# A change to a kernel

A Trainium2 kernel in Tile. Each change is traced through the code before it is run; then its result is given, and at the end why.

## The inputs

From the reference program:

~~~python
D_MODEL = 1024
BATCH = 1
SEQ = 1024
DEPTH = 1
GRID_W = 64
N_Q_HEADS = 8
N_KV_HEADS = 2
HEAD_DIM = 64
ATTN_WIDTH = N_Q_HEADS * HEAD_DIM
KV_WIDTH = N_KV_HEADS * HEAD_DIM
Q_BLOCK = 128
ROPE_THETA = 10000.0
DN_HEADS = 8
DN_HEAD_DIM = 64
DN_WIDTH = DN_HEADS * DN_HEAD_DIM
CONV_WIDTH = 5
CHUNK = 64
N_BRANCHES = 2
N_EXPERTS = 16
CAPACITY_FACTOR = 2
D_EXPERT = 1024
EPS = 1e-6
IN_SPLITS = (ATTN_WIDTH, KV_WIDTH, KV_WIDTH, DN_WIDTH, DN_WIDTH, DN_WIDTH, DN_WIDTH, 2 * DN_HEADS, 2 * DN_HEADS, N_BRANCHES * D_MODEL)
D_IN = sum(IN_SPLITS)
kernel_name = "hybrid_gqa_gdn_ec_moe_block"
_drawn_inputs = setup_inputs
def setup_inputs(seed: int = 0) -> dict:
    key = jax.random.key(seed)
    ks = jax.random.split(key, 24)
    f32 = jnp.float32
    def nrm(k, shape, fan_in):
        return jax.random.normal(k, shape, f32) * (fan_in ** -0.5)
    def gain(k, shape):
        return 1.0 + 0.02 * jax.random.normal(k, shape, f32)
    dt = jnp.exp(jax.random.uniform(ks[11], (DEPTH, 2, DN_HEADS), f32, np.log(1e-3), np.log(1e-1)))
    return {
        'x': jax.random.normal(ks[0], (BATCH, SEQ, D_MODEL), f32),
        'c': jax.random.normal(ks[1], (BATCH, D_MODEL), f32),
        'w_ada': nrm(ks[2], (DEPTH, D_MODEL, 6 * D_MODEL), D_MODEL),
        'b_ada': 0.01 * jax.random.normal(ks[3], (DEPTH, 6 * D_MODEL), f32),
        'norm1_w': gain(ks[4], (DEPTH, D_MODEL)),
        'w_in': nrm(ks[5], (DEPTH, D_MODEL, D_IN), D_MODEL),
        'q_norm_w': gain(ks[6], (DEPTH, HEAD_DIM)),
        'k_norm_w': gain(ks[7], (DEPTH, HEAD_DIM)),
        'conv_w': nrm(ks[8], (DEPTH, CONV_WIDTH, 3 * DN_WIDTH), CONV_WIDTH),
        'a_log': jnp.log(jax.random.uniform(ks[9], (DEPTH, 2, DN_HEADS), f32, 1.0, 16.0)),
        'dt_bias': dt + jnp.log(-jnp.expm1(-dt)),
        'dn_norm_w': gain(ks[10], (DEPTH, DN_HEAD_DIM)),
        'w_attn_up': nrm(ks[12], (DEPTH, ATTN_WIDTH, D_MODEL), ATTN_WIDTH),
        'w_dn_up': nrm(ks[13], (DEPTH, DN_WIDTH, D_MODEL), DN_WIDTH),
        'w_o': nrm(ks[14], (DEPTH, D_MODEL, D_MODEL), D_MODEL),
        'norm2_w': gain(ks[15], (DEPTH, D_MODEL)),
        'w_router': nrm(ks[16], (DEPTH, D_MODEL, N_EXPERTS), D_MODEL),
        'w_gate': nrm(ks[17], (DEPTH, N_EXPERTS, D_MODEL, D_EXPERT), D_MODEL),
        'w_up': nrm(ks[18], (DEPTH, N_EXPERTS, D_MODEL, D_EXPERT), D_MODEL),
        'w_down': nrm(ks[19], (DEPTH, N_EXPERTS, D_EXPERT, D_MODEL), D_EXPERT),
    }
def setup_inputs(seed=0):
    import zlib
    import numpy as np
    out = dict(_drawn_inputs(seed))
    spreads = {}
    factors = {'b_ada': 3.378,
     'norm1_w': 3.487,
     'q_norm_w': 8.0,
     'k_norm_w': 8.0,
     'dn_norm_w': 5.019,
     'norm2_w': 2.842}
    for name, (base, spread) in spreads.items():
        noise = np.random.default_rng([zlib.crc32(name.encode()), seed]).standard_normal(out[name].shape)
        drawn = base * np.exp(spread * noise) if base else spread * noise
        out[name] = __import__('jax').numpy.asarray(drawn.astype(out[name].dtype))
    for name, factor in factors.items():
        out[name] = (out[name] * factor).astype(out[name].dtype)
    return out
~~~

## The kernel

This version passes the check below. Parts that the changes do not touch are left out, as marked.

~~~python
from contextlib import ExitStack
import numpy as np
import concourse.bass as bass
import concourse.tile as tile
from concourse import mybir
F = mybir.dt.float32
R = mybir.dt.float32r
I32 = mybir.dt.int32
U32 = mybir.dt.uint32
BF = mybir.dt.bfloat16
AF = mybir.ActivationFunctionType
OP = mybir.AluOpType
AX = mybir.AxisListType
PSUM = bass.MemoryType.PSUM
DRAM = bass.MemoryType.DRAM
D = 1024
S = 1024
NT = 8
C_Q, C_K, C_V, C_DQ, C_DK, C_DV, C_DZ, C_BA, C_G = 0, 512, 640, 768, 1280, 1792, 2304, 2816, 2848
EPS = 1e-6
NEXP = 16
CAP = 128
INV = 8
NGA = 5
QKV = 0, 2, 4
DLY = 3
# ... lines 27 to 33 stand in the diff
PLACE = {4: (0, 0), 5: (0, 64), 6: (1, 0), 7: (0, 0)}
JOINS = 5, 7
RING = ['wraw', 'wraw', 'wh', 'wh', 'wl', 'g7', 'g8', 'g3', 'g4', 'g5', 'g6', 'g17', 'g18', 'g12', 'g11', 'g9', 'g10', 'g13', 'e0', 'e1', 'e2', 'hTh4', 'hTh5', 'g1', 'g2', 'g14', 'g15', 'wl', 'g16', 'hTl5', 'g0']
SETS = [('hTh0', 'hTl0'), ('hTh1', 'hTl1'), ('hTh2', 'hTl2'), ('hTh3', 'hTl3')]
EARLY = {1: 4, 2: 3, 5: 4}
FIRST = ((C_BA, 32), (C_DK, 128), (C_DV, 128))
# ... lines 40 to 42 left out
    same = (a // 64) == (b // 64)
# ... lines 44 to 72 left out
class K:
# ... lines 74 to 77 left out
    def pool(self, st, name, bufs=1, space=None, side=None):
        kw = dict(name=name, bufs=bufs)
        if space is not None:
            kw["space"] = space
        if side is not None:
            kw["side"] = side
        if space is not DRAM:
            kw["reuse_waits"] = "tile"
        return st.enter_context(self.tc.tile_pool(**kw))
# ... lines 87 to 97 left out
        for _ in range(3):
# ... lines 99 to 114 left out
    def split(self, pool, src, shape, tag, bufs=None):
        nc = self.nc
        hi = pool.tile(shape, R, name=tag + "h", tag=tag + "h", bufs=bufs)
        lo = pool.tile(shape, R, name=tag + "l", tag=tag + "l", bufs=bufs)
# ... lines 119 to 123 left out
    def setup(self):
# ... lines 125 to 133 left out
        self.ones = cp.tile([128, 128], F, name="ones")
        nc.vector.memset(self.ones, 1.0)
        self.one = cp.tile([128, 1], R, name="one")
        nc.scalar.copy(self.one, self.ones[:, 0:1])
        i = self.i
        rows = cp.tile([128, 128], F, name="rows")
# ... lines 140 to 146 left out
        self.rows = rows
    def start(self):
        nc, i = self.nc, self.i
        with ExitStack() as st:
            pp = self.pa
            xp = self.pool(st, "xload", bufs=3)
            wp = self.pool(st, "adaw", bufs=3)
# ... lines 154 to 160 left out
            for k in range(8):
                wt = wp.tile([128, 2, 8, 128], F, name="wt", bufs=3)
                for s in range(2):
                    c0 = s * D + k * 128
# ... lines 165 to 172 left out
            prow = pp.tile([128, 128], F, name="tr", bufs=2)
# ... lines 174 to 177 left out
            cs = self.cp.tile([128, 8], F, name="cs")
# ... lines 179 to 197 left out
                    pt = pp.tile([128, 4, 128], F, name="tr", bufs=2)
# ... lines 199 to 201 left out
            pj = [self.pair(), self.pair(), [pp.tile([128, 512], F, name="dn", bufs=2) for _ in range(2)]]
            self.hTh, self.hTl = [], []
            def mods(k):
                wt = wts[k]
                acc = wp.tile([128, 2, 128], F, name="acc", bufs=2)
                nc.vector.tensor_scalar(acc, wt[:, :, 0], cs[:, 0:1], None, op0=OP.mult)
                for kk in range(1, 7):
                    nc.vector.scalar_tensor_tensor(acc, wt[:, :, kk], cs[:, kk:kk + 1], acc, op0=OP.mult, op1=OP.add)
                pm = pp.tile([128, 2], F, name="tr", bufs=2)
                for s in range(2):
                    nc.tensor.matmul(pm[:, s:s + 1], wt[:, s, 7], cs[:, 7:8], start=True, stop=False,
                                     skip_group_check=True)
                    nc.tensor.matmul(pm[:, s:s + 1], acc[:, s], self.ones[:, 0:1], start=False, stop=True,
                                     skip_group_check=True)
                mod = sp.tile([128, 2], F, name="mod", bufs=8)
                nc.vector.tensor_add(mod, pm, colt[:, 16 + k:32:8])
                g1 = sp.tile([128, 1], F, name="g1", bufs=8)
                nc.vector.scalar_tensor_tensor(g1, mod[:, 1:2], 1.0, colt[:, 8 + k:9 + k], op0=OP.add, op1=OP.mult)
                return mod, g1
            m = [mods(k) for k in range(2)]
            for k in range(8):
                mod, g1 = m[k]
                hi = self.hp.tile([128, S], R, name=f"hTh{k}")
                lo = self.hp.tile([128, S], R, name=f"hTl{k}")
                nc.scalar.activation(hi, xt[:, k], AF.Identity, bias=mod[:, 0:1], scale=g1)
                h = xp.tile([128, S], F, name="x", bufs=8)
                nc.scalar.activation(h, xt[:, k], AF.Identity, bias=mod[:, 0:1], scale=g1)
                nc.vector.tensor_sub(lo, h, hi.bitcast(F))
                self.hTh.append(hi)
                self.hTl.append(lo)
                if k + 2 < 8:
                    m.append(mods(k + 2))
                for (wh, wl, n), ps in zip(first, pj):
                    self.proj_k(ps, wh, wl, n, k)
            return pj
    def proj_load(self, col, n=128, pool=None, queue=None):
        nc = self.nc
        pool = pool or self.wp
        raw = pool.tile([128, 8, n], F, name="wraw", bufs=2)
        (queue or nc.gpsimd).dma_start(raw[:, :, :n], self.i["w_in"][0, :, col:col + n].rearrange("(k p) c -> p k c", p=128))
        wh = pool.tile([128, 8, n], R, name="wh", bufs=2)
# ... lines 243 to 248 stand in the diff
            for q in range(2):
                self.nc.tensor.matmul(ps[q][:n], w[:, k, :n], x[k][:, q * 512:(q + 1) * 512],
                                      start=(k == 0 and w is wh and x is self.hTh), stop=(k == 7 and w is wl))
    def proj_ahead(self, col):
        self.ahead[col] = self.proj_load(col)
    def proj(self, col, n=128):
        wh, wl = self.ahead.pop(col, None) or self.proj_load(col, n)
        ps = self.pair()
        for k in range(8):
            self.proj_k(ps, wh, wl, n, k)
        return ps
    def dn_group(self, kind, p, ps=None):
        nc, sp = self.nc, self.ap
        col = {"q": C_DQ, "k": C_DK, "v": C_DV}[kind] + p * 128
        g = {"q": 0, "k": 4, "v": 8}[kind] + p
        ps = ps or self.proj(col)
# ... lines 265 to 271 left out
        for t in range(1, 5):
            nc.vector.scalar_tensor_tensor(y, xc[:, t:t + S], w(t), y, op0=OP.mult, op1=OP.add)
        th = sp.tile([128, S], F, name="th", bufs=1)
        nc.scalar.activation(th, y, AF.Tanh, scale=0.5)
        nc.vector.scalar_tensor_tensor(y, th, 1.0, y, op0=OP.add, op1=OP.mult)
        if kind != "v":
            yv = y.rearrange("p (n x c) -> p n x c", x=2, c=64)
            kv = self.kq[p].rearrange("p (n x) s c -> p n x s c", x=2)
            for x in range(2):
                pos = x if kind == "k" else 1 - x
                nc.scalar.copy(kv[:, :, x, pos, :], yv[:, :, x, :])
# ... lines 283 to 286 left out
            pt = self.pa.tile([128, 4, 128], F, name="tr", bufs=2)
# ... lines 288 to 308 left out
        if kind == "k":
# ... lines 310 to 312 left out
            vs = sp.tile([128, 16], F, name="vs", bufs=4)
            nc.vector.scalar_tensor_tensor(vs, r, 0.5, sk, op0=OP.mult, op1=OP.mult)
            self.vs[p] = vs
    def dn_gates(self, ps):
# ... lines 317 to 320 left out
        pt = self.pa.tile([128, NT, 32], F, name="tr", bufs=2)
# ... lines 322 to 354 left out
        gs = self.fp.tile([128, 2, NT, 2, 8], R, name="gs", tag="y", bufs=2)
# ... lines 356 to 360 left out
        eg = sp.tile([128, NT, 2, 16], F, name="eg", tag="sq", bufs=1)
# ... lines 362 to 365 left out
            pe = self.pa.tile([128, NT, 2, 8], F, name="tr", bufs=2)
# ... lines 367 to 370 left out
            pg = self.pa.tile([128, NT, 2, 4], F, name="tr", bufs=2)
# ... lines 372 to 377 left out
        pd = self.pa.tile([128, NT, 2, 8], F, name="tr", bufs=2)
# ... lines 379 to 386 left out
        for d, turn in ((0, lambda a: a), (1, rev1)):
            nc.scalar.copy(gls[:, :, d * 4:d * 4 + 4], turn(gl[:, :, d * 4:d * 4 + 4]))
        egs = self.ab.tile([128, 2, 16, 8], F, name="egs")
        ev = eg.rearrange("p j x e -> p (j x) e")
        for x in range(2):
            for s in range(2):
                lo, hi = (slice(64 * y, 64 * y + 64) for y in ((x + s) % 2, (1 - x + s) % 2))
                nc.scalar.copy(egs[lo, s, x::2, :], ev[lo, x::2, 0:8])
                nc.scalar.copy(egs[hi, s, x::2, :], rev1(ev[hi, 1 - x::2, 8:16]))
        self.egs, self.gls, self.dk = egs, gls, dk
    def dn_scalars(self):
# ... lines 398 to 411 left out
        for x in range(2):
            rows = slice(64 * x, 64 * x + 64)
# ... lines 414 to 426 left out
    def dn_tile(self, j):
        nc, sp = self.nc, self.ap
        pgs = [self.pa.tile([128, 2, 4, 64], F, name="dn", bufs=2) for _ in range(2)]
        for h in range(8):
            p, hp = divmod(h, 2)
            hb = 64 * hp
            for x in range(2):
                kk = self.kq[p][hb:hb + 64, 2 * j + x, x, :]
                qq = self.kq[p][hb:hb + 64, 2 * j + x, 1 - x, :]
                for s, rhs in enumerate((kk, qq)):
                    nc.tensor.matmul(pgs[hp][64 * x:64 * x + 64, s, p, :], kk, rhs, start=True, stop=True,
                                     skip_group_check=True)
        nat = lambda t: t.rearrange("p (q e c) -> p e q c", e=2, c=64)
        for d in range(2):
            inc = (self.LE, self.GE)[d][:, None, 0:64].to_broadcast([128, 8, 64])
            pD = self.pa.tile([128, 512], F, name="tr", bufs=2)
# ... lines 443 to 449 left out
            at = sp.tile([128, 512], F, name="at", bufs=2)
# ... lines 451 to 457 left out
            for x in range(2):
                n = 2 * j + x
                rows = lambda b, e: nn[64 * x + 32 * b:64 * x + 32 * b + 32].rearrange(
# ... lines 461 to 468 left out
    def dn_invert(self, pool, parts):
        nc = self.nc
        nbs, ws, tmps = self.nb, [], []
        for d in range(2):
# ... lines 473 to 477 left out
            ws.append(w)
            tmps.append(pool.tile([128, 2, 32, 32], F, name=f"wtmp{d}"))
        total, cost = sum(q * (32 - q) + 60 for q in range(1, 32)), 0
        for q in range(1, 32):
            sub = []
            with self.tc.manual_schedule(engines={mybir.EngineType.DVE}):
                for d, (nb, w, tmp) in enumerate(zip(nbs, ws, tmps)):
                    j = 32 - q if d == 0 else q - 1
                    rows = slice(0, j) if d == 0 else slice(j + 1, 32)
                    cols = slice(j, 32) if d == 0 else slice(0, j + 1)
                    shp = [128, 2, rows.stop - rows.start, cols.stop - cols.start]
                    t = tmp[:, :, rows, cols]
                    nc.vector.tensor_mul(t, nb[:, :, rows, j:j + 1].to_broadcast(shp),
                                         w[:, :, j:j + 1, cols].to_broadcast(shp))
                    sub.append((w[:, :, rows, cols], t))
# ... lines 493 to 495 left out
            if cost >= total / parts:
                cost -= total / parts
                yield
        for d in range(2):
            nc.sync.dma_start(self.w_d[d], ws[d].rearrange("p b s c -> p (b s c)"))
            nc.scalar.copy(tmps[d][:, 0], ws[d][:, d].rearrange("p s c -> p c s"))
            nc.scalar.dma_start(self.wt_d[d], tmps[d][:, 0].rearrange("p c s -> p (c s)"))
# ... lines 503 to 509 stand in the diff
        self.pt = self.misc.tile([128, 8, 32], F, name="pt")
        t = u("g2", (128, 2, 8, 64), name="W")
        self.W = [t[:, x] for x in range(2)]
        nc.gpsimd.memset(t, 0.0)
        self.Ot = [u(f"g{3 + k}", (128, 2, 512), name="O") for k in range(4)]
        self.kv = [u(f"g{7 + k}", (128, 2, 512), name="kv") for k in range(2)]
        self.sa = u("g9", (128, 2, 8, 64), name="sa")
        self.kqs = [u(f"g{10 + d}", (128, 2, 4, 128), name="kqs") for d in range(2)]
        t = [u(f"g{12 + k}", (128, 2, 8, 64), name="st") for k in range(4)]
        self.X, self.tq, self.mw2 = t[0][:, 0], t[0][:, 1], t[1][:, 0].rearrange("p h c -> p (h c)")
        self.va, self.vb, self.sg = t[1][:, 1], t[2][:, 0], t[2][:, 1]
# ... lines 521 to 527 stand in the diff
    def scan_load(self, t):
        nc = self.nc
        w = self.W[t % 2]
        nf, at, kv = self.nf, self.sa[:, t % 2], self.kv[t % 2]
        kq, quads = [], []
        ns = (t, 15 - t)
        for d, n in enumerate(ns):
            x = n % 2
            src = self.w_d[d].rearrange("(n h) (b s c) -> n b s h c", h=8, b=2, s=32)
            nsrc = self.n_d[d, n].rearrange("h s c -> s h c")
            for b in range(2):
                nc.sync.dma_start(w[64 * x + 32 * b:64 * x + 32 * b + 32, :, b * 32:b * 32 + 32], src[n, b])
            f, o = slice(64 * x + 32 * d, 64 * x + 32 * d + 32), slice(64 * x + 32 - 32 * d, 64 * x + 64 - 32 * d)
            nc.sync.dma_start(nf[f], nsrc)
            nc.sync.dma_start(self.wt[f], self.wt_d[d].rearrange("(n h) (c s) -> n c h s", h=8, s=32)[n])
            quads.append((f, o, slice(32 * d, 32 * d + 32), slice(32 - 32 * d, 64 - 32 * d)))
        for d, n in enumerate(ns):
            r = slice(64 * (n % 2), 64 * (n % 2) + 64)
            k = self.kqs[d][:, t % 2]
            nc.sync.dma_start(k, self.kq_d[n])
            kq.append(k)
            nc.sync.dma_start(kv[r], self.kv_d[n // 2, r])
            nc.sync.dma_start(at[r].rearrange("p h c -> p (h c)"), self.a_d[d, n // 2, r])
        return w, at, kv, kq, nf, quads
    def scan_merge(self, ops):
        nc = self.nc
        w, nf, quads = ops[0], ops[4], ops[5]
        wt, pt = self.wt, self.pt
        pq = self.pa.tile([128, 8, 32], F, name="tr", bufs=2)
        for h in range(8):
            for f, o, cf, co in quads:
                nc.tensor.matmul(pq[o, h], nf[f, h], wt[f, h], start=True, stop=True, skip_group_check=True)
        for f, o, cf, co in quads:
            nc.scalar.activation(pt[o], pq[o], AF.Copy, scale=-1.0)
        yield
        pr = self.pa.tile([128, 8, 32], F, name="tr", bufs=2)
        for h in range(8):
            for f, o, cf, co in quads:
                nc.tensor.matmul(pr[f, h], pt[o, h], w[o, h, co], start=True, stop=True, skip_group_check=True)
        for f, o, cf, co in quads:
            nc.scalar.copy(w[f, :, co], pr[f])
    def scan_step(self, t, ops):
        nc = self.nc
        w, at, kv, kq = ops[:4]
        ns = (t, 15 - t)
        rs = [slice(64 * (n % 2), 64 * (n % 2) + 64) for n in ns]
        os = [slice(64 - 64 * (n % 2), 128 - 64 * (n % 2)) for n in ns]
        x = self.X
# ... lines 576 to 585 stand in the diff
        nc.vector.tensor_mul(tq, pk[1], eg(1))
        ot = self.O(min(t, 15 - t))
        if t > 7:
            nc.vector.tensor_add(tq, tq, ot)
        yield
        pv = self.pa.tile([128, 8, 64], F, name="dn", bufs=2)
        for h in range(8):
            for r in rs:
                nc.tensor.matmul(pv[r, h], w[r, h], x[r, h], start=True, stop=True, skip_group_check=True)
        va = self.va
        vb = self.vb
        bs = lambda s: self.bs[:, t, s, :].unsqueeze(2).to_broadcast([128, 8, 64])
# ... lines 598 to 600 left out
        yield
        if t < 15:
            sg = self.sg
            nc.vector.tensor_mul(sg, self.Sc, self.gls[:, t].unsqueeze(2).to_broadcast([128, 8, 64]))
            pu = [self.pa.tile([128, 4, 64], F, name=n, bufs=2) for n in ("dn", "tr")]
            for h in range(8):
                hr = slice(64 * (h % 2), 64 * (h % 2) + 64)
                for d, r in enumerate(rs):
                    nc.tensor.matmul(pu[d][hr, h // 2], kv[r, 0, h * 64:h * 64 + 64], vb[r, h],
# ... lines 610 to 618 stand in the diff
                nc.tensor.matmul(po[os[d], h], at[rs[d], h], va[rs[d], h], start=True, stop=True,
                                 skip_group_check=True)
        nc.vector.tensor_add(ot, tq, po)
    def scan_post(self, m):
        nc = self.nc
        o = self.O(m)
        sq, pool = self.osq, self.misc
        zt = self.zt.rearrange("p (g t) -> p g t", g=4)
        ns = sorted((m, 15 - m), key=lambda n: 1 - n % 2)
        for b, n in enumerate(ns):
# ... lines 629 to 634 stand in the diff
        nc.vector.tensor_scalar(ss, ss, 1.0 / 64, None, op0=OP.mult)
        nc.vector.scalar_tensor_tensor(v, self.ssqs[:, m], 64 * EPS, ss, op0=OP.mult, op1=OP.add)
        r = self.rsqrt(pool, v, 8, "ro")
        on = self.on
        nc.vector.tensor_mul(on, o, r.unsqueeze(2).to_broadcast([128, 8, 64]))
        yield
        pt = self.pa.tile([128, 4, 128], F, name="tr", bufs=2)
        for p in range(4):
            self.transpose(pt[:, p], on[:, 2 * p:2 * p + 2].rearrange("p h c -> p (h c)"))
        dn = self.dnf.rearrange("p (g t) -> p g t", g=4)
        nc.vector.scalar_tensor_tensor(dn, pt, self.colt[:, 92:93], zt, op0=OP.mult, op1=OP.mult)
        for b, n in enumerate(ns):
            nc.sync.dma_start(self.dn_d[:, :, n * 64:n * 64 + 64].rearrange("g p t -> p g t"),
                              dn[:, :, 64 * b:64 * b + 64])
    def rope_weights(self):
        nc, i = self.nc, self.i
        self.rw = self.misc.tile([128, 2, 2, 64], F, name="rw")
        for m, nm in enumerate("qk"):
            w = i[nm + "_norm_w"]
            nc.sync.dma_start(self.rw[:, m, 0], w.to_broadcast([128, 64]))
            wv = w.rearrange("o (a s f) -> o a s f", a=2, s=2)
            tv = self.rw[:, m, 1].rearrange("p (a s f) -> p a s f", a=2, s=2)
            for s in range(2):
                nc.sync.dma_start(tv[:, :, s], wv[:, :, 1 - s].to_broadcast([128, 2, 16]))
        nc.vector.tensor_scalar(self.rw[:, 0], self.rw[:, 0], 0.125, None, op0=OP.mult)
    def attn_prep(self, j, wk, psp):
        nc = self.nc
        sl = slice(j * 128, (j + 1) * 128)
        raw = wk.tile([128, 6, 128], F, name="qraw", bufs=1)
        nc.sync.dma_start(raw, self.qkv_d[:, :, sl].rearrange("g p t -> p g t"))
        rp = wk.tile([128, 2, 64], F, name="rp", bufs=1)
        nc.sync.dma_start(rp.rearrange("p a c -> p (a c)"), self.rope_d[:, j * 128:(j + 1) * 128])
        yield
        tab = wk.tile([128, 2, 2, 64], F, name="tab", bufs=1)
        for m in range(2):
            nc.gpsimd.tensor_mul(tab[:, m], rp, self.rw[:, m])
        pq = psp.tile([128, 512], F, name="tr", bufs=2)
        for g in range(4):
            self.transpose(pq[:, g * 128:(g + 1) * 128], raw[:, g])
        pk = psp.tile([128, 256], F, name="tr", bufs=2)
# ... lines 675 to 692 stand in the diff
            sv = tab[:, m, 1].rearrange("p (a s f) -> p a s f", a=2, s=2)
# ... lines 694 to 712 stand in the diff
            for h in range(4):
                src = hl[:, b * 4 + h].rearrange("p s c -> p (s c)") if b < 2 else \
                    kk[:, h // 2, h % 2].rearrange("p t c -> p (t c)")
                self.transpose(pt[:, h], src)
            t = wk.tile([128, 4, 128], R, name="qst", bufs=2)
# ... lines 718 to 720 left out
    def attn_load(self, bp):
        nc = self.nc
        self.kT = [bp.tile([128, 2, S], R, name=f"kT{a}") for a in range(2)]
        self.qTs = [bp.tile([128, 512], R, name=f"qT{n}") for n in range(2)]
        self.vS = bp.tile([128, NT, 2, 128], R, name="vS")
        self.rv = self.misc.tile([128, 8, NT], F, name="rv")
        nc.sync.dma_start(self.kT[0].bitcast(F), self.kT_d[0:2].rearrange("h p t -> p h t"))
        for n in range(2):
            nc.sync.dma_start(self.qTs[n].bitcast(F), self.qT_d[0, :, n * 512:(n + 1) * 512])
        nc.sync.dma_start(self.vS.bitcast(F), self.vS_d.rearrange("j p (a c) -> p j a c", a=2))
        nc.sync.dma_start(self.kT[1].bitcast(F), self.kT_d[2:4].rearrange("h p t -> p h t"))
    def attn_setup(self):
        self.aP = [self.unit(g, (128, 2, 512), R, name="aP") for g in ("g17", "g18", "g12")]
# ... lines 734 to 736 left out
    def attn_sums(self, g):
# ... lines 738 to 741 left out
        ps = self.pa.tile([128, 512], F, name="dn", bufs=2)
# ... lines 743 to 746 left out
        hi, lo = self.hTh[4 + g], self.hTl[4 + g]
        eng = nc.gpsimd if g < 3 else nc.vector
        for q in range(2):
            qs = slice(q * 512, (q + 1) * 512)
# ... lines 751 to 757 left out
    def attn_scores(self, h, half, i):
# ... lines 759 to 763 left out
        ps = self.pa.tile([128, 2, 512], F, name="pj", bufs=2)
        for s in range(2):
            for kh in range(2):
                nc.tensor.matmul(ps[:, kh], qT[:, i * 128:(i + 1) * 128],
                                 self.kT[a][:, s, kh * 512:(kh + 1) * 512], start=(s == 0), stop=(s == 1),
                                 skip_group_check=True)
        m = self.misc.tile([128, 1], F, name="am", bufs=4)
        ps = ps.rearrange("p a k -> p (a k)")
        nc.vector.reduce_max(m, ps, axis=AX.X, negate=True)
        p = self.unit(("wraw", "wraw", "wh", "wh", "wl", "wl", "g7", "g8")[half * 4 + i], name="ap")
        nc.scalar.activation(p, ps, AF.Exp, bias=m, scale=1.0, accum_out=self.rv[:, h, half * 4 + i:half * 4 + i + 1])
        return p
    def attn_values(self, h, half, ps4, c, po):
        nc = self.nc
        pt = self.pa.tile([128, 4, 128], F, name=PT[c % len(PT)], bufs=2)
# ... lines 779 to 785 left out
        yield
# ... lines 787 to 789 left out
    def attn_out(self, h, half, po):
        b = 64 * (h % 2)
        r, o = slice(b, b + 64), slice(64 - b, 128 - b)
        q = slice(half * 512, (half + 1) * 512)
        t = self.ans[h // 2 % 2]
        self.nc.scalar.copy(t[r, q], po[o])
        self.nc.vector.tensor_add(t[r, q], t[r, q], po[r])
    def mod_tiles(self, mw, macc):
        self.mw, self.macc = mw, macc
    def mods(self, g0, g1):
# ... lines 800 to 805 stand in the diff
            row, q = divmod(g, 2)
            return row, slice(q * 512, (q + 1) * 512), 2 * D + row * D + q * 512
        g, k = divmod(n - DLY, 8)
        if k == 7 and g >= g0:
# ... lines 810 to 820 stand in the diff
            nc.sync.dma_start(self.mod_d[row:row + 1, qs], mb)
        if n < 8 * g1:
            g, k = divmod(n, 8)
            c0 = place(g)[2]
            w, acc = self.mw[n % len(self.mw)], self.macc[:, g % 2]
            nc.sync.dma_start(w, i["w_ada"][0, k * 128:(k + 1) * 128, c0:c0 + 512])
            if k:
# ... lines 828 to 901 stand in the diff
        with ExitStack() as stm:
            self.ab = self.pool(self.root, "ab")
            dnp = self.pool(stm, "dn_d", space=DRAM)
            self.kq_d = dnp.tile([16, 128, 4, 128], F, name="kq_d")
            self.kv_d = dnp.tile([NT, 128, 2, 512], F, name="kv_d")
            self.qT_d = dnp.tile([8, 128, S], F, name="qT_d")
            self.kT_d = dnp.tile([4, 128, S], F, name="kT_d")
            self.vS_d = dnp.tile([NT, 128, 256], F, name="vS_d")
            self.rv_d = dnp.tile([8, S], F, name="rv_d")
            self.mod_d = dnp.tile([4, D], F, name="mod_d")
# ... lines 912 to 924 left out
            self.hp = self.pool(self.root, "hT", side="right")
            self.wp = self.pool(self.root, "win", side="right")
            self.pa = self.pool(self.root, "pa", space=PSUM)
            self.ahead = {}
            self.lo = nc.vector
            first = self.start()
            self.fp = self.pool(self.root, "fill")
# ... lines 932 to 934 left out
            self.mod_tiles([nbp.tile([128, 512], F, name=f"mw{n}") for n in range(MWB)],
                           nbp.tile([128, 2, 512], F, name="macc"))
            mods = self.mods(0, MODG)
# ... lines 938 to 940 left out
            with ExitStack() as st2:
                self.ap = self.pool(st2, "dnprep", side="right")
                self.kq = [self.ap.tile([128, 16, 2, 64], F, name=f"kq{p}") for p in range(4)]
# ... lines 944 to 950 left out
                for p in range(4):
                    for kind in "kvq":
                        self.dn_group(kind, p, {("k", 0): first[1], ("v", 0): first[2]}.get((kind, p)))
                        mod(MODS[0])
# ... lines 955 to 965 left out
            with ExitStack() as st2:
                fills = [(self.qkv_group, C_Q, g) for g in range(3, 6)]
                fills += [(self.gate_group, C_G, g) for g in range(NGA)]
                iv = self.pool(st2, "invert", side="right")
                inv = self.dn_invert(iv, INV)
                for n, (f, c, g) in enumerate(fills):
# ... lines 972 to 975 left out
                    next(inv, None)
                    mod(MODS[1])
                for _ in inv:
                    pass
                mod(1000)
                self.lo = nc.vector
            stn.close()
            self.G = self.pool(self.root, "G")
            self.misc = self.pool(self.root, "misc")
            sta = ExitStack()
            ak = self.pool(sta, "aprep", side="right")
            self.scan_setup()
# ... lines 988 to 994 stand in the diff
            self.naP = 0
            self.attn_setup()
            for u in range(16):
                po = self.pa.tile([128, 512], F, name="tr", bufs=2)
                nxt, vals = [], []
                for i in range(4):
                    for c in (2 * i, 2 * i + 1):
                        if u < 15 and c % 2 == 0:
                            nxt.append(self.attn_scores((u + 1) // 2, (u + 1) % 2, i))
                        vals.append(self.attn_values(u // 2, u % 2, ps4, c, po))
                        next(vals[-1])
                        if len(vals) > 2:
                            next(vals.pop(0), None)
                    if i == 2 and u and u % 4 == 0:
                        self.attn_sums(u // 4 - 1)
                while vals:
                    next(vals.pop(0), None)
                self.attn_out(u // 2, u % 2, po)
                ps4 = nxt
# ... lines 1014 to 1016 left out
            sta.close()
            self.merge()
    def dn_split(self, g):
        nc = self.nc
        hi, lo = self.hTh[g], self.hTl[g]
        for q in range(2):
            qs = slice(q * 512, (q + 1) * 512)
            t = self.dnx[:, q]
            nc.sync.dma_start(t, self.dn_d[g, :, qs])
            nc.scalar.copy(hi[:, qs], t)
            nc.gpsimd.tensor_sub(lo[:, qs], t, hi[:, qs].bitcast(F))
    def qkv_group(self, g):
        nc = self.nc
        ps = self.proj(C_Q + g * 128)
        for q in range(2):
            t = self.fp.tile([128, 512], F, name="y", bufs=2)
            nc.scalar.copy(t, ps[q])
            nc.scalar.dma_start(self.qkv_d[g, :, q * 512:(q + 1) * 512], t)
    def dz_group(self, g):
        nc = self.nc
        ps = self.proj(C_DZ + g * 128)
        for q in range(2):
            th = self.fp.tile([128, 512], F, name="y", bufs=2)
            nc.scalar.activation(th, ps[q], AF.Tanh, scale=0.5)
            nc.vector.scalar_tensor_tensor(th, th, 1.0, ps[q], op0=OP.add, op1=OP.mult)
            nc.sync.dma_start(self.dz_d[g, :, q * 512:(q + 1) * 512], th)
    def late_fill(self):
        nc = self.nc
        late = [(C_DZ, self.dz_d, g) for g in range(4)] + [(C_G, self.gate_d, g) for g in range(NGA, 16)]
        w = self.proj_load(late[0][0] + late[0][2] * 128)
# ... lines 1047 to 1057 stand in the diff
                                         start=(k == 0 and a is wh and x is self.hTh), stop=(k == 7 and a is wl))
                        yield
            for q in range(2):
                th = self.fp.tile([128, 512], F, name="y", bufs=2)
                nc.scalar.activation(th, ps[q], AF.Tanh, scale=0.5)
                if c == C_DZ:
                    nc.vector.scalar_tensor_tensor(th, th, 1.0, ps[q], op0=OP.add, op1=OP.mult)
                (nc.sync if c == C_DZ else nc.scalar).dma_start(dst[g, :, q * 512:(q + 1) * 512], th)
    def gate_group(self, g):
        nc = self.nc
        ps = self.proj(C_G + g * 128)
        for q in range(2):
            th = self.fp.tile([128, 512], F, name="y", bufs=2)
            nc.scalar.activation(th, ps[q], AF.Tanh, scale=0.5)
            nc.scalar.dma_start(self.gate_d[g, :, q * 512:(q + 1) * 512], th)
    def merge(self):
        nc, i, u = self.nc, self.i, self.unit
        self.ring, self.sets, self.split_ahead, self.nsplit = [], [], [], 0
        raws = [u(g, (128, 2, 4, 128), name="uraw") for g in ("g1", "g2")]
        ths = [u(g, (128, 2, 512), name="uth") for g in ("g16", "g0")]
        uws = [u(g, (128, 2, 4, 128), R, name="uw") for g in ("g14", "g15")]
        self.choice_setup()
        self.m = [[u(g, (128, 2, 512), name="m") for g in gs]
                  for gs in (("g3", "g4", "g5", "g6"), ("g17", "g18", "g12", "g11"))]
        wor = [u(g, name="wor") for g in ("wraw", "wraw", "wh", "wh", "wl", "wl", "g7", "g8")]
        self.hi = self.hTh[0:4] + self.hTl[0:4]
        self.lo_ = [u(g, dt=R, name="wol") for g in ("g9", "g10", "g13", "e0", "e1", "e2")] + self.hTh[4:6]
        order = [(1, 0)] + [t for g in range(1, 8) for t in ((1, g), (0, g - 1))] + [(0, 7)]
        for n, (x, g) in enumerate(order):
            raw = raws[n // 2 % 2][:, n % 2]
            src = i["w_dn_up"] if x else i["w_attn_up"]
            nc.sync.dma_start(raw, src[0, :, g * 128:(g + 1) * 128].rearrange("(k p) c -> p k c", p=128))
            wh, wl = (uws[n % 2][:, y] for y in range(2))
            nc.scalar.copy(wh, raw)
            nc.vector.tensor_sub(wl, raw, wh.bitcast(F))
            hi, lo = (t[0:4] if x else t[4:8] for t in (self.hTh, self.hTl))
            pss = self.pair()
            for q, ps in enumerate(pss):
                qs = slice(q * 512, (q + 1) * 512)
# ... lines 1097 to 1122 left out
    def w_o(self):
        nc, i, u, wk = self.nc, self.i, self.unit, self.ep
        self.mhl = [[u(g, (128, 8, 128), R, name="mhl") for g in gs] for gs in (("g1", "g2"), ("g14", "g15"))]
        for ps, _ in self.wo_tile(0):
# ... lines 1127 to 1133 left out
        for t, row in ((sh2, 1), (g2, 2), (self.gt2, 3)):
# ... lines 1135 to 1140 left out
        rows = wk.tile([24, 128], F, name="rrows", bufs=1)
        for r, src in enumerate((self.mod_d[1:2], self.mod_d[2:3], i["norm2_w"])):
            nc.sync.dma_start(rows[r * 8:r * 8 + 8], src.rearrange("o (k p) -> (o k) p", p=128))
        pc = self.pa.tile([128, 128], F, name="tr", bufs=2)
# ... lines 1145 to 1148 left out
        pr = self.pa.tile([128, NEXP], F, name="tr", bufs=2)
# ... lines 1150 to 1177 left out
    def wo_tile(self, j):
# ... lines 1179 to 1185 left out
        pq = self.pair()
        steps = [(k, qs) for k in range(8) for qs in ((0, 1),)] if j < 7 else [(k, (q,)) for q in range(2) for k in range(8)]
        for s, (k, qs) in enumerate(steps):
# ... lines 1189 to 1193 left out
    def wo_post(self, j, pq, g2, sh2, wr, rc, wk):
# ... lines 1195 to 1198 left out
        for q in range(2):
            qs = slice(q * 512, (q + 1) * 512)
            nc.vector.tensor_add(x[:, qs], x[:, qs], pq[q])
            pt = self.pa.tile([128, 4, 128], F, name="dn", bufs=2)
# ... lines 1203 to 1213 left out
        pl = self.pa.tile([128, NEXP], F, name="tr", bufs=2)
# ... lines 1215 to 1220 left out
        s = wk.tile([128, 1], F, name="rs", bufs=2)
# ... lines 1222 to 1224 left out
        pa = self.pa.tile([128, 128], F, name="tr", bufs=2)
# ... lines 1226 to 1243 left out
    def choice_setup(self):
# ... lines 1245 to 1253 left out
        self.slot = cp.tile([128, NT, NEXP], F, name="slot")
# ... lines 1255 to 1289 left out
    def sort_tile(self, t, pool, n):
# ... lines 1291 to 1293 left out
        src = self.sc[:n + 32, t]
# ... lines 1295 to 1315 left out
        x, _ = self.sort_tile(0, pool, NEXP)
# ... lines 1317 to 1334 left out
        pt = self.pa.tile([128, NEXP], F, name="tr", bufs=2)
# ... lines 1336 to 1340 left out
        pn = self.pa.tile([128, NEXP], F, name="tr", bufs=2)
        for j in range(NT):
            nc.tensor.matmul(pn, self.tri[:, 1], m[:, j, 0], start=(j == 0), stop=(j == NT - 1))
        pp = self.pa.tile([128, NT, 2, NEXP], F, name="dn", bufs=2)
# ... lines 1345 to 1366 left out
        pt = self.pa.tile([128, 4, 128], F, name="dn", bufs=2)
# ... lines 1368 to 1382 left out
        raw = self.unit(place, name="er")
# ... lines 1384 to 1391 left out
        raw, (hi, lo) = self.ring[n].rearrange("p (k c) -> p k c", k=2), self.sets[n % len(SETS)]
# ... lines 1393 to 1402 left out
        def weights(after=None):
# ... lines 1404 to 1408 left out
            pt = self.pa.tile([128, 4, 128], F, name="dn", bufs=2)
# ... lines 1410 to 1447 left out
            py = [self.pa.tile([128, 512], F, name="tr", bufs=2) for _ in range(2)]
# ... lines 1449 to 1474 left out
def kernel(**inputs):
# ... lines 1476 to 1484 left out
    for name, a in zip(("masks", "rope"), shape_constants()):
        arrays[f"const_{name}_dram"] = a
        consts.append(nc.dram_tensor(f"const_{name}_dram", a.shape, F, kind="ExternalInput").ap())
# ... lines 1488 to 1492 left out
~~~

## The check

Each version is built for the chip and then run in the instruction-level simulator with its race detector on. The run must end, and the outputs must be finite and agree with the reference within bounds. A version can fail by a data race, a semaphore race, a deadlock, NaN or inf, wrong values, a read of memory that it has not written, or a refusal by the build. The simulator fills memory that was never written with NaN and refuses most reads of bytes that still belong to an earlier tile. Tile gives a tile its slot at its first write; tiles of one tag take their slots in the order in which the code first writes them, while other ready work may be reordered; a deadlock over slots is found when the kernel is built.

## Change 1, to the kernel above

~~~diff
--- before.py
+++ after.py
@@ -27,7 +27,7 @@
 MWB = 3
 MODG = 5
 MODS = 2, 2, 2
-FILL = 12, 10, 8, 8, 48
+FILL = 8, 10, 10, 10, 48
 END = 6, 6, 6, 6
 POSTS = 0.2, 0.5
 PT = "dn", "tr", "dn"
@@ -243,6 +243,16 @@
         wl = pool.tile([128, 8, n], R, name="wl", bufs=2)
         nc.scalar.copy(wh[:, :, :n], raw[:, :, :n])
         self.lo.tensor_sub(wl[:, :, :n], raw[:, :, :n], wh[:, :, :n].bitcast(F))
+        return wh, wl
+    def raw_load(self, col):
+        raw = self.wp.tile([128, 8, 128], F, name="wraw", bufs=2)
+        self.nc.gpsimd.dma_start(raw, self.i["w_in"][0, :, col:col + 128].rearrange("(k p) c -> p k c", p=128))
+        return raw
+    def raw_split(self, raw):
+        wh = self.wp.tile([128, 8, 128], R, name="wh", bufs=2)
+        wl = self.wp.tile([128, 8, 128], R, name="wl", bufs=2)
+        self.nc.scalar.copy(wh, raw)
+        self.lo.tensor_sub(wl, raw, wh.bitcast(F))
         return wh, wl
     def proj_k(self, ps, wh, wl, n, k):
         for w, x in ((wh, self.hTh), (wh, self.hTl), (wl, self.hTh)):
@@ -503,7 +513,7 @@
         yield
     def scan_setup(self):
         nc, u = self.nc, self.unit
-        self.St = u("g0", (128, 2, 4, 128), name="St")
+        self.mb = u("g0", (128, 2, 512), name="mb")[0:1, 0]
         t = u("g1", name="Sc")
         self.Sc = t[:, 0:512].rearrange("p (h c) -> p h c", c=64)
         self.nf, self.wt = (t[:, x:x + 256].rearrange("p (h c) -> p h c", c=32) for x in (512, 768))
@@ -521,7 +531,6 @@
         self.osq, self.on = t[3][:, 0], t[3][:, 1]
         t = u("g16", (128, 2, 512), name="dz")
         self.dnf, self.zt = t[:, 0], t[:, 1]
-        nc.vector.memset(self.St, 0.0)
         nc.vector.memset(self.Sc, 0.0)
     def O(self, s):
         return self.Ot[s // 2][:, s % 2].rearrange("p (h c) -> p h c", c=64)
@@ -576,10 +585,12 @@
         tq = self.tq
         pk = [self.pa.tile([128, 8, 64], F, name="dn", bufs=2) for _ in range(2)]
         for y, rows in zip(pk, (rs, os)):
-            for p in range(4):
-                for d, r in enumerate(rows):
-                    nc.tensor.matmul(y[r, 2 * p:2 * p + 2, :].rearrange("p h c -> p (h c)"), kq[d][:, p, r],
-                                     self.St[:, d, p, :], start=True, stop=True, skip_group_check=True)
+            for turn in ((0, 1), (1, 0)):
+                for p in range(4):
+                    for d, hp in enumerate(turn):
+                        hr, r = slice(64 * hp, 64 * hp + 64), rows[d]
+                        nc.tensor.matmul(y[r, 2 * p + hp], kq[d][hr, p, r], self.Sc[hr, d * 4 + p],
+                                         start=True, stop=True, skip_group_check=True)
         eg = lambda s: self.egs[:, s, t].unsqueeze(2).to_broadcast([128, 8, 64])
         nc.vector.tensor_mul(x, pk[0], eg(0))
         nc.vector.tensor_sub(x, kv[:, 1].rearrange("p (h c) -> p h c", c=64), x)
@@ -610,9 +621,6 @@
                                      start=True, stop=True, skip_group_check=True)
             for d in range(2):
                 nc.vector.tensor_add(self.Sc[:, d * 4:d * 4 + 4], sg[:, d * 4:d * 4 + 4], pu[d])
-                for hp in range(2):
-                    hr = slice(64 * hp, 64 * hp + 64)
-                    nc.scalar.copy(self.St[hr, d, :, hr], self.Sc[hr, d * 4:d * 4 + 4])
         po = self.pa.tile([128, 8, 64], F, name="dn", bufs=2)
         for h in range(8):
             for d in range(2):
@@ -629,6 +637,7 @@
             nc.sync.dma_start(zt[:, :, 64 * b:64 * b + 64],
                               self.dz_d[:, :, n * 64:n * 64 + 64].rearrange("g p t -> p g t"))
         nc.scalar.activation(sq, o, AF.Square)
+        yield
         ss = pool.tile([128, 8], F, name="oss", bufs=2)
         nc.vector.tensor_reduce(ss, sq, axis=AX.X, op=OP.add)
         v = pool.tile([128, 8], F, name="ov", bufs=2)
@@ -675,18 +684,28 @@
         for g in range(2):
             self.transpose(pk[:, g * 128:(g + 1) * 128], raw[:, 4 + g])
         sq = wk.tile([128, 640], F, name="asq", bufs=1)
+        xq = wk.tile([128, 8, 64], F, name="xnq", bufs=1)
+        xk = wk.tile([128, 2, 64], F, name="xnk", bufs=1)
+        vv = pk[:, 128:256].rearrange("p (a c) -> p a c", c=64)
+        vs = wk.tile([128, 2, 2, 64], R, name="vst", bufs=1)
+        nc.scalar.copy(xq.rearrange("p h c -> p (h c)"), pq)
         nc.scalar.activation(sq[:, 0:512], pq, AF.Square)
+        nc.scalar.copy(vs[:, :, 0], vv)
+        nc.scalar.copy(xk.rearrange("p h c -> p (h c)"), pk[:, 0:128])
         nc.scalar.activation(sq[:, 512:640], pk[:, 0:128], AF.Square)
+        nc.vector.tensor_sub(vs[:, :, 1], vv, vs[:, :, 0].bitcast(F))
+        nc.sync.dma_start(self.vS_d[j], vs.rearrange("p a s c -> p (a s c)").bitcast(F))
+        yield
         ss = wk.tile([128, 10], F, name="ass", bufs=2)
         nc.vector.tensor_reduce(ss, sq.rearrange("p (h c) -> p h c", c=64), axis=AX.X, op=OP.add)
         nc.vector.tensor_scalar(ss, ss, 1.0 / 64, EPS, op0=OP.mult, op1=OP.add)
         r = self.rsqrt(wk, ss, 10, "ra")
+        yield
         rot = sq.rearrange("p (h c) -> p h c", c=64)
-        for nm, src, h0, nh in (("q", pq, 0, 8), ("k", pk, 8, 2)):
+        turned = []
+        for nm, xn, h0, nh in (("q", xq, 0, 8), ("k", xk, 8, 2)):
             m = 0 if nm == "q" else 1
-            xn = wk.tile([128, nh, 64], F, name="xn" + nm, bufs=1)
-            nc.vector.tensor_mul(xn, src[:, 0:nh * 64].rearrange("p (h c) -> p h c", c=64),
-                                 r[:, h0:h0 + nh].unsqueeze(2).to_broadcast([128, nh, 64]))
+            nc.vector.tensor_mul(xn, xn, r[:, h0:h0 + nh].unsqueeze(2).to_broadcast([128, nh, 64]))
             t2 = wk.tile([128, nh, 64], F, name="t2" + nm, bufs=1)
             xv = xn.rearrange("p h (a s f) -> p h a s f", a=2, s=2)
             tv = t2.rearrange("p h (a s f) -> p h a s f", a=2, s=2)
@@ -694,19 +713,18 @@
             for s in range(2):
                 nc.vector.tensor_mul(tv[:, :, :, s], xv[:, :, :, 1 - s],
                                      sv[:, None, :, s].to_broadcast([128, nh, 2, 16]))
+            turned.append((m, xn, t2, h0, nh))
+        yield
+        for m, xn, t2, h0, nh in turned:
             nc.vector.tensor_mul(xn, xn, tab[:, m, 0:1, :].to_broadcast([128, nh, 64]))
             nc.vector.tensor_add(rot[:, h0:h0 + nh], xn, t2)
         hl = wk.tile([128, 10, 2, 64], F, name="hl", bufs=1)
         nc.scalar.copy(hl[:, :, 0].bitcast(R), rot)
+        yield
         nc.vector.tensor_sub(hl[:, :, 1], rot, hl[:, :, 0])
         kk = wk.tile([128, 2, 2, 2, 64], F, name="kk", bufs=1)
-        nc.gpsimd.tensor_copy(kk[:, :, :, 0], hl[:, 8:10])
-        nc.gpsimd.tensor_copy(kk[:, :, :, 1], hl[:, 8:10])
-        vv = pk[:, 128:256].rearrange("p (a c) -> p a c", c=64)
-        vs = wk.tile([128, 2, 2, 64], R, name="vst", bufs=1)
-        nc.scalar.copy(vs[:, :, 0], vv)
-        nc.vector.tensor_sub(vs[:, :, 1], vv, vs[:, :, 0].bitcast(F))
-        nc.sync.dma_start(self.vS_d[j], vs.rearrange("p a s c -> p (a s c)").bitcast(F))
+        for c in range(2):
+            nc.scalar.copy(kk[:, :, :, c], hl[:, 8:10])
         for b in range(3):
             yield
             pt = psp.tile([128, 4, 128], F, name="tr", bufs=2)
@@ -800,6 +818,44 @@
         for n in range(8 * g0, 8 * g1 + DLY):
             self.mod_step(n, g0, g1)
             yield True
+    def mod_place(self, g):
+        row, q = divmod(g, 2)
+        return row, slice(q * 512, (q + 1) * 512), 2 * D + row * D + q * 512
+    def mods_late(self, g0, g1):
+        nc, i = self.nc, self.i
+        done = None
+        for n0 in range(8 * g0, 8 * g1, len(self.mw)):
+            ns = range(n0, min(n0 + len(self.mw), 8 * g1))
+            for n in ns:
+                g, k = divmod(n, 8)
+                c0 = self.mod_place(g)[2]
+                nc.sync.dma_start(self.mw[n - n0], i["w_ada"][0, k * 128:(k + 1) * 128, c0:c0 + 512])
+                if k == 7:
+                    nc.sync.dma_start(self.mb, i["b_ada"][:, c0:c0 + 512])
+            yield True
+            if done is not None:
+                self.mod_sum(done)
+                done = None
+            for n in ns:
+                yield True
+                g, k = divmod(n, 8)
+                acc = self.macc[:, g % 2]
+                if k:
+                    nc.vector.scalar_tensor_tensor(acc, self.mw[n - n0], self.cs[:, k:k + 1], acc, op0=OP.mult, op1=OP.add)
+                else:
+                    nc.vector.tensor_scalar(acc, self.mw[n - n0], self.cs[:, 0:1], None, op0=OP.mult)
+                if k == 7:
+                    done = g
+            yield True
+        if done is not None:
+            self.mod_sum(done)
+    def mod_sum(self, g):
+        nc = self.nc
+        row, qs, _ = self.mod_place(g)
+        ps = self.pa.tile([128, 512], F, name="tr", bufs=2)
+        nc.tensor.matmul(ps[0:1], self.ones[:, 0:1], self.macc[:, g % 2], start=True, stop=True)
+        nc.vector.tensor_add(self.mb, self.mb, ps[0:1])
+        nc.sync.dma_start(self.mod_d[row:row + 1, qs], self.mb)
     def mod_step(self, n, g0, g1):
         nc, i = self.nc, self.i
         def place(g):
@@ -810,11 +866,7 @@
             row, qs, c0 = place(g)
             ps = self.pa.tile([128, 512], F, name="tr", bufs=2)
             acc = self.macc[:, g % 2]
-            hi, lo = (self.fp.tile([128, 512], R, name="y", bufs=2) for _ in range(2))
-            nc.scalar.copy(hi, acc)
-            nc.gpsimd.tensor_sub(lo, acc, hi.bitcast(F))
-            for s, t in enumerate((hi, lo)):
-                nc.tensor.matmul(ps[0:1], self.one, t, start=(s == 0), stop=(s == 1))
+            nc.tensor.matmul(ps[0:1], self.ones[:, 0:1], acc, start=True, stop=True)
             mb = self.fp.tile([128, 512], F, name="y", bufs=2)[0:1]
             nc.sync.dma_start(mb, i["b_ada"][:, c0:c0 + 512])
             nc.vector.tensor_add(mb, mb, ps[0:1])
@@ -828,74 +880,58 @@
                 nc.vector.scalar_tensor_tensor(acc, w, self.cs[:, k:k + 1], acc, op0=OP.mult, op1=OP.add)
             else:
                 nc.vector.tensor_scalar(acc, w, self.cs[:, 0:1], None, op0=OP.mult)
-    @staticmethod
-    def in_turn(gs):
-        for g in gs:
-            yield from g
-            yield
     def scan(self, late, ak, sta):
         behind = []
         def fill(n):
             for _ in range(n):
                 next(late, None)
-        def some(n):
-            for _ in range(n):
-                if behind:
-                    g = behind.pop(0)
-                    if next(g, 0) is None:
-                        behind.append(g)
-        def begin(g):
-            if next(g, 0) is None:
-                behind.append(g)
-        cur = iter(())
-        ops = self.scan_load(0)
-        prep = self.attn_prep(0, ak, self.pa)
-        next(prep)
-        fill(FILL[4])
-        for _ in self.scan_merge(ops):
-            fill(6)
-        for t in range(16):
-            nxt = self.scan_load(t + 1) if t < 15 else None
-            step = self.scan_step(t, ops)
-            next(step)
-            merge = self.scan_merge(nxt) if nxt else iter(())
-            for _ in cur:
-                pass
-            if prep:
-                cur = prep
-                begin(prep)
-            prep = self.attn_prep(t + 1, ak, self.pa) if t < 7 else None
-            if prep:
-                next(prep)
-            fill(FILL[0])
-            next(merge, None)
-            next(step)
-            fill(FILL[1])
-            some(1)
-            next(step, None)
-            next(merge, None)
-            fill(FILL[2])
-            some(1)
-            fill(FILL[3])
-            if t > 7:
-                begin(self.scan_post(15 - t))
-            some(2)
-            if t == 8:
-                while behind:
-                    some(1)
-                sta.close()
-                self.attn_load(self.pool(sta, "attn", side="right"))
-            ops = nxt
-            for _ in range(MODS[2]):
-                next(self.more, None)
+        def slot():
+            for g in behind[:]:
+                if next(g, 0) == 0:
+                    behind.remove(g)
+        ET = mybir.EngineType
+        with self.tc.manual_schedule(engines={ET.DVE, ET.PE, ET.Activation, ET.SP}):
+            ops = self.scan_load(0)
+            behind.append(self.attn_prep(0, ak, self.pa))
+            slot()
+            fill(FILL[4])
+            for _ in self.scan_merge(ops):
+                fill(6)
+            for t in range(16):
+                nxt = self.scan_load(t + 1) if t < 15 else None
+                step = self.scan_step(t, ops)
+                merge = self.scan_merge(nxt) if nxt else iter(())
+                next(step)
+                slot()
+                fill(FILL[0])
+                next(merge, None)
+                next(step)
+                slot()
+                fill(FILL[1])
+                next(step, None)
+                next(merge, None)
+                if t > 7:
+                    behind.append(self.scan_post(15 - t))
+                slot()
+                fill(FILL[2])
+                slot()
+                fill(FILL[3])
+                if t < 7:
+                    behind.append(self.attn_prep(t + 1, ak, self.pa))
+                elif t == 7:
+                    behind.append(self.mods_late(MODG, 8))
+                slot()
+                if t == 8:
+                    sta.close()
+                    self.attn_load(self.pool(sta, "attn", side="right"))
+                ops = nxt
+            while behind:
+                slot()
         ps4 = []
         for i in range(4):
             fill(END[i])
             ps4.append(self.attn_scores(0, 0, i))
-            some(1)
         fill(10000)
-        while behind:
-            some(1)
         return ps4
     def mixer(self):
         nc, i = self.nc, self.i
@@ -988,7 +1024,6 @@
             self.rope_weights()
             t = self.unit("g17", (128, 2, 512), name="mw")
             self.mod_tiles([t[:, 0], t[:, 1], self.mw2], self.unit("g18", (128, 2, 512), name="macc"))
-            self.more = self.mods(MODG, 8)
             late = self.late_fill()
             next(late)
             ps4 = self.scan(late, ak, sta)
@@ -1047,11 +1082,13 @@
         for n, (c, dst, g) in enumerate(late):
             wh, wl = w
             if n + 1 < len(late):
-                w = self.proj_load(late[n + 1][0] + late[n + 1][2] * 128)
+                raw = self.raw_load(late[n + 1][0] + late[n + 1][2] * 128)
             if n == 0:
                 yield
             ps = self.pair()
             for k in range(8):
+                if k == 4 and n + 1 < len(late):
+                    w = self.raw_split(raw)
                 for a, x in ((wh, self.hTh), (wh, self.hTl), (wl, self.hTh)):
                     for q in range(2):
                         nc.tensor.matmul(ps[q], a[:, k], x[k][:, q * 512:(q + 1) * 512],
~~~

### Trace

1. Hunks in order.
- `FILL` becomes 8, 10, 10, 10, 48: how many `late` yields run between scan stages.
- `raw_load`/`raw_split`: tags wraw, wh, wl (bufs=2) in `self.wp`.
- `scan_setup`: unit g0 goes from `St` to `mb`, a [1,512] slice; the `St` memset goes.
- `scan_step`: the `pk` matmuls become K=64, reading `kq[d][hr, p, r]` and `self.Sc[hr, d*4+p]`, into two "dn" PSUM tiles; the ScalarE copies into `St` go.
- `scan_post`: one more yield.
- `attn_prep`: `xq`, `xk`, `vs` are copied out of `pq`/`pk` early; four more yields; the `kk` copies move to ScalarE.
- `mod_place`, `mods_late`, `mod_sum`: `self.mw`, `self.macc`, `self.mb`, a "tr" tile, `mod_d`.
- `mod_step`: one fp32 matmul on `acc` in place of the hi/lo pair.
- `scan`: the whole loop under `manual_schedule` on DVE, PE, ACT, SP, with `slot()`.
- `mixer`: `self.more` goes.
- `late_fill`: the split moves to k == 4.

2. Values of the `pk` matmuls. The old `St[hr, d, :, hr]` was block-diagonal, so columns hp*64.. of the output got `kq[d][hr, p, r].T @ Sc[hr, d*4+p]`. The new matmul computes the same product into `y[r, 2*p+hp]`. Both operands start at partition 64*hp, and out is [64,64]. `memset(self.Sc, 0.0)` remains, so t=0 reads written bytes. Turns (0,1) and (1,0) cover all four (d, hp) pairs for each p, so every element of `y` is written once. Each matmul has start=True and stop=True; a later first_mm clears bits only and nothing accumulates. The arithmetic is unchanged.

3. PSUM banks of the `pk` matmuls. Each `y` is [128,8,64] fp32 = 2048 B per partition, one bank. At t=0, rs = [0:64, 64:128].
- Turn (0,1), p=0..3: d=0 uses row tile 0 and writes partitions 0:64; d=1 uses row tile 64 and writes 64:128.
- Turn (1,0): d=0 uses row tile 64 and writes 0:64; d=1 uses row tile 0 and writes 64:128.
The old matmuls had K=128, one row tile. Now two row tiles write one bank. Do they meet in one bank × quadrant? The Trainium skill, "PSUM — Partial Sum Buffer", says two TensorE writes from different row tiles of one tiling mode into one bank × quadrant collide, and quotes the vendor that different row tiles may not access one bank at the same time and that software must synchronise them.

4. Sequence in one bank (row tile → partitions): #1 0→lo, #2 64→hi, ..., #7 0→lo, #8 64→hi, #9 64→lo, #10 0→hi, and so on to #16.
- Adjacent pairs such as #1/#2 have different row tiles but different quadrants, which the measured rule (one bank × quadrant) does not cover.
- #7 (row 0, lo, head 6) and #9 (row 64, lo, head 1) have different row tiles in the same quadrants 0-1. So do #8 and #10 in quadrants 2-3.
- Is #9 held behind #7? #9 shares row tile 64 with #8, so it follows #8 through the same rows of the array. The Trainium skill, "TensorE: Matmul & The Clock Gate", says matmuls start and end in program order, but that matmuls on different row tiles overlap. #7 therefore ends no later than #8, and #9 streams after #8. The same holds for #10 behind #9, which shares #8's row tile.
- No semaphore separates #7 from #9, and Tile gives TensorE pairs queue order only. The ordering rests on the intervening same-row matmul. This is a possible bank conflict, not a certain one, and it recurs twice per step.

5. `attn_prep` timing, five slots per t. The generator has 8 yields: after the loads, after the copies, after rsqrt, after `turned`, after `hl` copy, and three in the b loop. That needs 9 calls. prep(t+1) is appended before slot 5 of t, so it gets calls 1 (t, s5), 2-6 (t+1), 7-9 (t+2, s1-s3).
- prep7: appended at t=6, finishes at t=8 s3, before `sta.close()` after s5. `attn_load` then reads `qT_d`/`kT_d` after their stores are traced.
- Overlap: prep(j) call 6 (the `hl[:,:,1]` subtract reading `rot`, and the `kk` copies) is in the same slot as prep(j+1) call 1, and comes first in `behind`. prep(j+1) writes `asq` at its call 2, after that read. It writes `hl` at call 5 (s4), after prep(j)'s last transpose at s3, and `kk` at call 6. `qraw` is released after call 2; `rp` is too.
- prep0 starts one call earlier in its frame and shows the same distances. No bufs=1 tag is needed while its holder's readers lie later in the trace.

6. "tr" slots (bufs=2) under a fixed order. `pq` and `pk` are both read out before the yield in call 2 (`xq`, `sq`, `vs`, `xk`). ScalarE and VectorE both read `pk`; Tile serialises same-bank pairs. `scan_merge` frees `pq` and `pr` within their segments, `pu` and `pk`/`pv`/`po` are consumed before their yields, and the `pt` copy lies in lines left out. No PSUM tile is held across a yield except the `pair()` of `late_fill`, which has no other user inside the block. No slot cycle appears.

7. `late_fill` weights. `raw_load` for n+1 is a GpSimd DMA into the other wraw slot; raw n was split at group n-1, k=4. `raw_split` at k=4 of group n needs the wh/wl slot of n-1, whose matmuls are all traced earlier. `wh, wl = w` is bound at the top, so rebinding `w` does not change group n. Calls: 48 + 12 + 16×38 = 668 of 15×48 = 720 yields, so the rest drains at `fill(10000)`, after the first `attn_scores` ask for wraw/wh; those sit outside the manual block, with `END` unchanged.

8. `mods_late(5, 8)`: n = 40..63 in 8 batches of 3, each with 5 yields, 41 calls from t=7 s5, ending at t=15 s5 or in the final `while`.
- k==7 at n=47 (batch 46-48): `mb` is loaded, n=47 accumulates into `macc[:,1]`, n=48 starts g=6 in `macc[:,0]`; `mod_sum(5)` runs in batch 49-51.
- n=55 (batch 55-57): `mb` is reloaded long after `mod_sum(5)` stored it; g=7 starts in `macc[:,1]` at n=56. `mod_sum(6)` runs in batch 58-60.
- n=63: the trailing `mod_sum(7)` stores row 3, second half.
Each `mw` is loaded before its read, and `mb` is written by DMA before the add. The add takes one PSUM input at partition 0.

9. `scan_post(m)`: 3 calls, at s3, s4, s5 of the same t, after `ot` is completed by the third `next(step)`. `osq`, `on`, `zt` are used by one post at a time. `O(15-t)` is not touched again.

10. `mod_step`: fp32 `ones[:, 0:1]` [128,1] against fp32 `acc` [128,512] gives [1,512], one bank, legal and no less exact. The removed GpSimd subtract and `St` copies fed nothing else printed. The `kk` ScalarE copies have three free dims, SBUF to SBUF.

11. Weighing. No certain fault follows from the printed lines: the values match, the generators finish before their pools close, and the slot order has no cycle. The riskiest new access is the pair of row tiles writing one `pk` bank; `for turn in ((0, 1), (1, 0))` keeps neighbours in different quadrants and puts a same-row matmul at the switch. A bank conflict there ranks first among possible faults, a deadlock under the fixed schedule second. The forecast is a pass.

Verdict before the run: it passes the check (chance of passing: 62 in 100).

### Result

The version failed with a data race.

~~~text
PsumBankConflict: PSUM bank conflict (core 0): PE WRITE(dn_3714) and the earlier PE WRITE(dn_3714) both use PSUM bank 6, partitions 0-31, and nothing orders them: the earlier instruction is PE instruction #1751 and engine PE is only synchronized with PE instructions through #1722. PSUM collision: two Tensor Engine matmuls from different row tiles (stationary operands at SBUF partitions 0 and 64, tiling mode 64x64) write the same PSUM bank quadrant (partitions 0-63 and 0-63) without ordering. The PE array runs different row tiles of one tiling mode concurrently; on trn2 this is NRT error 1004 (PSUM_COLLISION) at 4 or more fp32 columns per matmul and silently wrong sums at 1-2 columns.
Prior Instruction I-3722 :  PE Matmult out=[dt.float32@dn_3714_set+384:[[512, 64], [1, 64]]] in=[dt.float32@Sc_3535_set+192:[[1024, 64], [1, 64]], dt.float32@kqs_3546_set+384:[[1024, 64], [1, 64]]] start_tensor_calc=True stop_tensor_calc=True tile_size=(64, 64) tile_position=(0, 0) 
Current Instruction I-3724 :  PE Matmult out=[dt.float32@dn_3714_set+64:[[512, 64], [1, 64]]] in=[dt.float32@Sc_3535_set+65536:[[1024, 64], [1, 64]], dt.float32@kqs_3546_set+65536:[[1024, 64], [1, 64]]] start_tensor_calc=True stop_tensor_calc=True tile_size=(64, 64) tile_position=(64, 0) 
~~~

## Trying a fix

Step 4 found this pair: I-3722 is its #7 (`dn_3714` offset 384, head 6, row tile 0) and I-3724 its #9 (offset 64, head 1, row tile 64). The same-row matmul between them gives no ordering, so a repair needs one bank per row tile.

~~~diff
--- before.py
+++ after.py
@@ -584,16 +584,18 @@
         x = self.X
         tq = self.tq
-        pk = [self.pa.tile([128, 8, 64], F, name="dn", bufs=2) for _ in range(2)]
-        for y, rows in zip(pk, (rs, os)):
+        pk = [self.pa.tile([128, 2, 4, 64], F, name="dn", bufs=2) for _ in range(2)]
+        for y, rows in enumerate((rs, os)):
             for turn in ((0, 1), (1, 0)):
                 for p in range(4):
                     for d, hp in enumerate(turn):
                         hr, r = slice(64 * hp, 64 * hp + 64), rows[d]
-                        nc.tensor.matmul(y[r, 2 * p + hp], kq[d][hr, p, r], self.Sc[hr, d * 4 + p],
+                        nc.tensor.matmul(pk[hp][r, y, p], kq[d][hr, p, r], self.Sc[hr, d * 4 + p],
                                          start=True, stop=True, skip_group_check=True)
-        eg = lambda s: self.egs[:, s, t].unsqueeze(2).to_broadcast([128, 8, 64])
-        nc.vector.tensor_mul(x, pk[0], eg(0))
+        eg = lambda s, hp: self.egs[:, s, t, hp::2].unsqueeze(2).to_broadcast([128, 4, 64])
+        for hp in range(2):
+            nc.vector.tensor_mul(x[:, hp::2], pk[hp][:, 0], eg(0, hp))
         nc.vector.tensor_sub(x, kv[:, 1].rearrange("p (h c) -> p h c", c=64), x)
-        nc.vector.tensor_mul(tq, pk[1], eg(1))
+        for hp in range(2):
+            nc.vector.tensor_mul(tq[:, hp::2], pk[hp][:, 1], eg(1, hp))
         ot = self.O(min(t, 15 - t))
         if t > 7:
~~~

Row tile `hp` now writes only `pk[hp]`, one 2 KiB bank, so no two row tiles meet in a bank. The count of "dn" tiles stays two, and heads 2p+hp land at `hp::2` of `x` and `tq`. Both tiles now live until the `tq` products, which precede `pv` and need nothing from it. The remaining risk is a second fault in the fixed schedule or in a left-out use of `eg`. Chance of passing: 83 in 100.

The patched version passed the check.

The run confirms the cure: each `pk` bank takes one row tile, with no wait added between the matmuls and the K=64 matmuls kept; it was not run on a chip. The fix text says that a repair "needs one bank per row tile"; that is one repair, and a semaphore wait between the two writes would be another. The price is four half-width products instead of two. No other printed place needs mending. The forecast's "no two row tiles meet in a bank" speaks of `pk`: `pv[r, h]` takes both in one bank, in different quadrants.

## Why change 1 failed

The Trainium skill, "PSUM — Partial Sum Buffer", gives the rule: different row tiles of one tiling mode writing one bank × quadrant collide unless software orders them. Before the change each `pk` matmul read `self.St[:, d, p, :]` over 128 partitions, so there was one row tile and queue order was enough. On a chip a collision at 64 columns raises error 1004; whether this pair overlaps there was not run.

The trace in hindsight. Step 4 named the reported pair, then softened the finding with "#7 therefore ends no later than #8, and #9 streams after #8", assuming that a matmul on the same row tile starts only once the earlier one has finished. The Trainium skill, "TensorE: Matmul & The Clock Gate", gives only start and end in program order, and says one matmul's drain overlaps the next one's fill. Step 4 itself noted "No semaphore separates #7 from #9", and step 3 had quoted that software must synchronise row tiles; `rows[d]` stays fixed while `hp` flips between turns, and nothing else in the code orders the two writes. Step 11 wrongly closed it with `for turn in ((0, 1), (1, 0))`. In step 4's sentence on #10, #10 has row tile 0, while #8 and #9 both have row tile 64, so no matmul on #10's own row tile stands between #8 and #10.

Step 7 miscounts, without effect on the verdict: `scan_merge` has one yield, so `fill(6)` before the loop runs once and the total is 48 + 6 + 16×38 = 662, not 668. Of the 58 yields left, the four `fill(END[i])` calls take 24 before `fill(10000)`. The patched version leaves the manual schedule, the second suspicion, untouched and passes the check.

To carry over. When a change splits a K=128 matmul into K=64 matmuls at partitions 0 and 64, list for each PSUM bank and quadrant which row tiles write it. An intervening matmul of the same tiling mode is no ordering: two row tiles of one tiling mode there need a wait or an explicit drain between them, or separate PSUM banks or quadrants.
